# A change to a kernel

A Trainium2 kernel in Tile. Each change is traced through the code before it is run; then its result is given, and at the end why.

## The inputs

From the reference program:

~~~python
D_MODEL = 1024
BATCH = 1
SEQ = 512
DEPTH = 2
HEAD_DIM = 64
ROPE_THETA = 10000.0
RMS_EPS = 1e-6
NEG_INF = -1e30
FORCE_SCORE = 1e9
BAND_BLK = 128
DIL_GROUPS = ((128, 1), (512, 4), (2048, 16))
A_GROUPS = len(DIL_GROUPS)
A_HEADS = 4
A_WIDTH = A_GROUPS * A_HEADS * HEAD_DIM
A_OUT = A_HEADS * HEAD_DIM
NSA_HEADS = 8
NSA_KV = 2
NSA_REP = NSA_HEADS // NSA_KV
NSA_Q_WIDTH = NSA_HEADS * HEAD_DIM
NSA_KV_WIDTH = NSA_KV * HEAD_DIM
NSA_BRANCHES = 3
CMP_LEN = 32
CMP_STRIDE = 16
CMP_HID = 256
SEL_LEN = 64
SEL_TOPK = 16
SEL_QBLK = 64
WIN_LEN = 512
D_FF = 2816
CONV_W = 3
N_MOD = 6
IN_SIZES = (A_WIDTH, A_WIDTH, A_WIDTH, NSA_Q_WIDTH,
            NSA_KV_WIDTH, NSA_KV_WIDTH, NSA_KV_WIDTH, NSA_KV_WIDTH, NSA_KV_WIDTH, NSA_KV_WIDTH,
            NSA_HEADS * NSA_BRANCHES, D_MODEL, D_MODEL)
N_IN = sum(IN_SIZES)
kernel_name = 'hybrid_dilated_nsa_convffn_adaln_block'
_drawn_inputs = setup_inputs
def setup_inputs(seed: int = 0) -> dict:
    key = jax.random.key(seed)
    ks = jax.random.split(key, 24)
    f32 = jnp.float32
    D = D_MODEL
    def nrm(k, shape, std):
        return jax.random.normal(k, shape, f32) * std
    return {
        'x': nrm(ks[0], (BATCH, SEQ, D), 1.0),
        'c': nrm(ks[1], (BATCH, D), 1.0),
        'norm1_g': 1.0 + nrm(ks[2], (DEPTH, D), 0.02),
        'norm2_g': 1.0 + nrm(ks[3], (DEPTH, D), 0.02),
        'final_g': 1.0 + nrm(ks[4], (D,), 0.02),
        'w_mod': nrm(ks[5], (DEPTH, D, N_MOD * D), 0.5 * D ** -0.5),
        'b_mod': nrm(ks[6], (DEPTH, N_MOD * D), 0.01),
        'w_in': nrm(ks[7], (DEPTH, D, N_IN), D ** -0.5),
        'cmp_pe_k': nrm(ks[8], (DEPTH, CMP_LEN, HEAD_DIM), 0.1),
        'cmp_pe_v': nrm(ks[9], (DEPTH, CMP_LEN, HEAD_DIM), 0.1),
        'cmp_w1_k': nrm(ks[10], (DEPTH, CMP_LEN * HEAD_DIM, CMP_HID), (CMP_LEN * HEAD_DIM) ** -0.5),
        'cmp_w2_k': nrm(ks[11], (DEPTH, CMP_HID, HEAD_DIM), CMP_HID ** -0.5),
        'cmp_w1_v': nrm(ks[12], (DEPTH, CMP_LEN * HEAD_DIM, CMP_HID), (CMP_LEN * HEAD_DIM) ** -0.5),
        'cmp_w2_v': nrm(ks[13], (DEPTH, CMP_HID, HEAD_DIM), CMP_HID ** -0.5),
        'w_br_a': nrm(ks[14], (DEPTH, A_OUT, D), A_OUT ** -0.5),
        'w_br_b': nrm(ks[15], (DEPTH, NSA_Q_WIDTH, D), NSA_Q_WIDTH ** -0.5),
        'w_out': nrm(ks[16], (DEPTH, D, D), D ** -0.5),
        'w_up': nrm(ks[17], (DEPTH, D, 2 * D_FF), D ** -0.5),
        'conv_w': nrm(ks[18], (DEPTH, CONV_W, 2 * D_FF), 0.5),
        'conv_b': nrm(ks[19], (DEPTH, 2 * D_FF), 0.01),
        'w_down': nrm(ks[20], (DEPTH, D_FF, D), D_FF ** -0.5),
    }
def setup_inputs(seed=0):
    import zlib
    import numpy as np
    out = dict(_drawn_inputs(seed))
    spreads = {}
    factors = {'norm1_g': 8.0,
     'norm2_g': 8.0,
     'final_g': 2.875,
     'b_mod': 6.003,
     'cmp_pe_k': 8.0,
     'cmp_pe_v': 7.875,
     'cmp_w1_k': 4.229,
     'cmp_w2_k': 4.299,
     'conv_b': 8.0}
    for name, (base, spread) in spreads.items():
        noise = np.random.default_rng([zlib.crc32(name.encode()), seed]).standard_normal(out[name].shape)
        drawn = base * np.exp(spread * noise) if base else spread * noise
        out[name] = jnp.asarray(drawn.astype(out[name].dtype))
    for name, factor in factors.items():
        out[name] = (out[name] * factor).astype(out[name].dtype)
    return out
~~~

## The kernel

This version passes the check below. Parts that the changes do not touch are left out, as marked.

~~~python
from contextlib import ExitStack, contextmanager
from itertools import chain, zip_longest
import numpy as np
import concourse.bass as bass
import concourse.tile as tile
from concourse import mybir
from concourse._compat import with_exitstack
F32 = mybir.dt.float32
F32R = mybir.dt.float32r
AF = mybir.ActivationFunctionType
ALU = mybir.AluOpType
AX = mybir.AxisListType
P = 128
S = 512
D = 1024
NB = S // P
KD = D // P
DEPTH = 2
HD = 64
DFF = 2816
NF = DFF // P
NU = 2 * NF
NCMP = 31
NEG = -1e30
EPS = 1e-6
LATER = 0
FIRST_PE = 2
STEP_W = 1
GATE_AT = 10
GATE_STEP = 10
WARM = 256
C_TRI = 0
C_G0 = C_TRI + 512
C_G2 = C_G0 + 256
C_CM = C_G2 + P
C_VAL = C_CM + 4 * 32
C_COSN = C_VAL + 4
C_SINN = C_COSN + 256
C_COSP = C_SINN + 256
C_SINP = C_COSP + 256
C_END = C_SINP + 256
def shape_constants():
    t = np.zeros((P, C_END), np.float32)
    q = np.arange(P)[:, None]
    k = np.arange(P)[None, :]
    tri = np.where(k <= q, 0.0, NEG)
    t[:, C_TRI + 384:C_TRI + 512] = tri
    t[:, C_G0:C_G0 + P] = np.where(k >= q, 0.0, NEG)
    t[:, C_G0 + P:C_G0 + 2 * P] = tri
# ... lines 50 to 60 left out
    sin2 = np.concatenate([-sin, sin], 1)
    for src, nat, per in ((cos2, C_COSN, C_COSP), (sin2, C_SINN, C_SINP)):
        t[:, nat:nat + 256] = src.reshape(NB, P, HD).transpose(1, 0, 2).reshape(P, 256)
        t[:, per:per + 256] = src.reshape(P, NB, HD).reshape(P, 256)
    idn = np.concatenate([np.eye(P), np.ones((P, P))], 1).astype(np.float32)
    return {"consts": t, "idn": idn}
def part(gen, n, context):
    for i in range(n):
        with context():
            next(gen, None)
        if i % 2:
            yield
def together(*gens):
    gens = list(gens)
    while gens:
        for g in list(gens):
            if next(g, gens) is gens:
                gens.remove(g)
class Trunk:
    KEEP = dict(st=3, wh=2, wl=2, h=16, tmp=3)
    SLOTS = {
        "Y": dict(o=8, dq=12, cst=1),
        "AT": dict(a=14, v=4, p=8, pt=4, dk=6, mac=1, mss=3, z32=1, sig=1, sall=2, sw=2, sz=1, stN=1, stP=1,
                   s16=4, hid=1, hidT=1, zv=1, w2=1, vc=1, den=8, nm=8),
        "ME": dict(yy=20, m=16, gate=2, xn=6),
        "FF": dict(act=44, gate=2, wr=16),
        "ST": dict(macc=8, ms=20, prod=8, ws=16),
    }
    WIDE = ("wr", "ms", "macc", "ws")
    PBUFS = dict(mm=4, at=4)
    def __init__(self, ctx, tc, io, dbg=None):
        self.tc, self.nc, self.io, self.dbg = tc, tc.nc, io, dbg or {}
        self.keep = ctx.enter_context(tc.tile_pool(name="keep", bufs=1, side="right"))
        self.ps = ctx.enter_context(tc.tile_pool(name="ps", bufs=1, space=bass.MemoryType.PSUM))
        self.dr = ctx.enter_context(tc.tile_pool(name="dr", bufs=1, space=bass.MemoryType.DRAM))
        self.tags = {}
        self.n = 0
    @contextmanager
    def scope(self, name):
        with self.tc.tile_pool(name=name, bufs=1, side="left", reuse_waits="tile") as pool:
            old = dict(self.tags)
            for tag, n in self.SLOTS[name].items():
                self.tags[tag] = (pool, n // 2 if tag in self.WIDE else n)
            yield
            self.tags = old
    def t(self, tag, shape, dt=F32, bufs=None):
        self.n += 1
        pool, n = self.tags.get(tag, (self.keep, bufs or self.KEEP.get(tag)))
        return pool.tile(shape, dt, tag=tag, name=f"{tag}_{self.n}", bufs=n)
    def pt(self, tag, shape=None):
        self.n += 1
        return self.ps.tile(shape or [P, 512], F32, tag=tag, name=f"p{tag}_{self.n}", bufs=self.PBUFS[tag])
    def dump(self, name, ap):
        if name in self.dbg:
            self.nc.sync.dma_start(self.dbg[name], ap)
    def load_x(self, b, half):
        self.x[b, half] = self.t("h", [P, 512])
        self.nc.sync.dma_start(self.x[b, half], self.xd[b * P:(b + 1) * P, half * 512:half * 512 + 512])
    def setup(self):
        nc, io = self.nc, self.io
        c = self.t("idn", [P, 2 * P], bufs=1)
        crow = self.t("crow", [KD, P], bufs=1)
        nc.sync.dma_start(crow, io["c"].rearrange("l (k p) -> (l k) p", p=P))
        nc.sync.dma_start(c, io["idn"])
        self.ident = c[:, 0:P]
        self.ones = c[:, P:2 * P]
        rows = self.t("st", [P, 3, P])
        nc.sync.dma_start(rows[0:96, 0, :], io["b_mod"].rearrange("l (k p) -> (l k) p", p=P))
        nc.sync.dma_start(rows[96:112, 0, :], io["norm1_g"].rearrange("l (k p) -> (l k) p", p=P))
        nc.sync.dma_start(rows[112:128, 0, :], io["norm2_g"].rearrange("l (k p) -> (l k) p", p=P))
        self.xd = io["x"][0]
        self.x = {}
        for b in range(NB):
            for half in range(2):
                self.load_x(b, half)
        p0 = self.pt("at")
        nc.tensor.transpose(p0[:, 0:KD], crow, self.ident[0:KD, 0:KD])
        cc = self.t("cc", [P, KD], bufs=1)
# ... lines 139 to 145 left out
        nc.vector.memset(self.nhalf, -0.5)
        p1 = self.pt("at")
        nc.tensor.transpose(p1[:, 0:P], rows[:, 0, :], self.ident)
        vc = self.t("veccol", [P, P], bufs=1)
        nc.vector.tensor_copy(vc, p1[:, 0:P])
        self.bmc = lambda l, g, k, n: vc[:, l * 48 + g * KD + k:l * 48 + g * KD + k + n]
        self.ngc = lambda l, which, k, n: vc[:, 96 + 16 * which + 8 * l + k:96 + 16 * which + 8 * l + k + n]
    def setup_late(self):
        nc, io = self.nc, self.io
# ... lines 155 to 168 left out
        cols = self.t("cols", [P, 128 + 352], bufs=1)
        p1 = self.pt("at")
        nc.tensor.transpose(p1[:, 0:64], rows[0:64, 0, :], self.ident[0:64, 0:64])
        nc.tensor.transpose(p1[:, 64:128], rows[0:64, 1, :], self.ident[0:64, 0:64])
        p2 = self.pt("at")
        nc.tensor.transpose(p2[:, 0:128], rows[:, 2, :], self.ident)
        nc.tensor.transpose(p2[:, 128:256], rows[:, 3, :], self.ident)
        nc.tensor.transpose(p2[:, 256:352], rows[0:96, 4, :], self.ident[0:96, 0:96])
        nc.vector.tensor_copy(cols[:, 0:128], p1[:, 0:128])
        nc.vector.tensor_copy(cols[:, 128:480], p2[:, 0:352])
        self.pec = lambda s, l: cols[:, off["cmp_pe_" + s] + 16 * l:off["cmp_pe_" + s] + 16 * l + 16]
        self.pesw = lambda s, l: cols[:, 64 + off["cmp_pe_" + s] + 16 * l:64 + off["cmp_pe_" + s] + 16 * l + 16]
        self.cwc = lambda l, w, k: cols[:, 128 + (l * 3 + w) * NU + k:128 + (l * 3 + w) * NU + k + 1]
        self.cbc = lambda l, k: cols[:, 128 + 264 + l * NU + k:128 + 264 + l * NU + k + 1]
    def load_consts(self):
        self.cst = self.t("cst", [P, C_END])
        self.nc.sync.dma_start(self.cst, self.io["consts"])
    @contextmanager
    def later(self, on=True):
        if on:
            with self.tc.high_priority(offset=-LATER):
                yield
        else:
            yield
    def mod_sum(self, l, g, c0, n, tags, out, vector=True):
        nc, io = self.nc, self.io
        acc = self.t(tags[0], [P, n])
        out.append(acc)
        nk = min(KD, 1024 // n) if tags[1] in self.WIDE else 1
        for k0 in range(0, KD, nk):
            w = self.t(tags[1], [P, nk, n])
# ... lines 200 to 211 left out
    def mod_cols(self, acc, p):
        for j in range(p.shape[-1]):
            self.nc.tensor.matmul(p[:, j:j + 1], acc[:, j * P:(j + 1) * P], self.ones[:, 0:1], start=True, stop=True)
    def mod_part(self, l, g, c0, n, tags):
        acc = []
        yield from self.mod_sum(l, g, c0, n, tags, acc)
        p = self.pt("at")[:, 0:n // P]
        self.mod_cols(acc[0], p)
        return p, self.bmc(l, g, c0 // P, n // P)
    def first_mod(self, AB):
        nc, io = self.nc, self.io
        def sums(c0, n, out):
            tags = ("macc", "ms")
            for _ in zip(self.mod_sum(0, 1, c0, n, tags, out), self.mod_sum(0, 0, c0, n, tags, out, False)):
                yield
# ... lines 227 to 248 left out
        for i, (c0, n) in enumerate(chunks):
# ... lines 250 to 259 left out
            A, B = AB[0][:, k:k + m], AB[1][:, k:k + m]
# ... lines 261 to 268 left out
    def warm(self):
        p = self.pt("at")
        for b in range(NB):
            for half in range(2):
                self.nc.tensor.matmul(p[:, 0:WARM], self.ident, self.x[b, half][:, 0:WARM], start=True, stop=True)
    def mod_scale(self, l, which, A, c0, n, tags):
        nc = self.nc
        A = A[:, c0 // P:(c0 + n) // P]
        p, b = yield from self.mod_part(l, 3 * which + 1, c0, n, tags)
        nc.vector.tensor_tensor(A, p, b, op=ALU.add)
        nc.vector.scalar_tensor_tensor(A, A, 1.0, self.ngc(l, which, c0 // P, n // P), op0=ALU.add, op1=ALU.mult)
    def mod_shift(self, l, which, B, c0, n, tags):
        p, b = yield from self.mod_part(l, 3 * which, c0, n, tags)
        self.nc.vector.tensor_tensor(B[:, c0 // P:(c0 + n) // P], p, b, op=ALU.add)
    def mod_affine(self, l, which, AB, c0, n, tags):
        yield from self.mod_scale(l, which, AB[0], c0, n, tags)
        yield from self.mod_shift(l, which, AB[1], c0, n, tags)
    def new_AB(self):
        return self.t("modA", [P, KD], bufs=3), self.t("modB", [P, KD], bufs=3)
    def gate_row(self):
        self.n += 1
        return self.dr.tile([D], F32, tag="gd", name=f"gd{self.n}", bufs=2)
    def mod_gate(self, l, which, row, n, tags):
        nc = self.nc
        gc = self.t("gcol", [P, KD], bufs=2)
        for c0 in range(0, D, n):
            p, b = yield from self.mod_part(l, 3 * which + 2, c0, n, tags)
            nc.vector.tensor_tensor(gc[:, c0 // P:(c0 + n) // P], p, b, op=ALU.add)
        nc.sync.dma_start(row.rearrange("(k p) -> p k", p=P), gc)
    def row_bc(self, row, tag="gate"):
        out = []
        for half in range(2):
            g = self.t(tag, [P, 512])
            self.nc.sync.dma_start(g, row[half * 512:half * 512 + 512].partition_broadcast(P))
            out.append(g)
        return out
    def rstd(self, b, scratch):
        nc = self.nc
        ss = self.t("ss", [P, 2], bufs=4)
        for half in range(2):
            nc.scalar.activation(scratch[half], self.x[b, half], AF.Square, accum_out=ss[:, half:half + 1])
        nc.vector.tensor_tensor(ss[:, 0:1], ss[:, 0:1], ss[:, 1:2], op=ALU.add)
        nc.vector.tensor_scalar(ss[:, 0:1], ss[:, 0:1], 1.0 / D, EPS, op0=ALU.mult, op1=ALU.add)
        r = self.t("rs", [P, 1], bufs=4)
        nc.gpsimd.tensor_tensor(r, ss[:, 0:1], self.nhalf, op=ALU.pow)
        return r
    def norm_rows(self, blocks, tag):
        out = []
        for b in blocks:
            xn = [self.t(tag, [P, 512]) for _ in range(2)]
            r = self.rstd(b, xn)
            for half in range(2):
                self.nc.vector.tensor_scalar(xn[half], self.x[b, half], r, None, op0=ALU.mult)
            out.append(xn)
        return out
    def norm_chunk(self, xn, k, b0, AB, HL):
# ... lines 325 to 331 left out
        A, B = AB[0][:, k:k + 1], AB[1][:, k:k + 1]
# ... lines 333 to 336 left out
    def new_H(self):
        H = ([], [])
        for k in range(KD):
            for x in H:
                x.append(self.t("h", [P, S], F32R))
        return H
    def norm(self, AB, tag):
        xn = self.norm_rows((0, 1), tag)
        H = self.new_H()
        for k in range(6):
            self.norm_chunk(xn, k, 0, AB, H)
        xm = self.norm_rows((2, 3), tag)
        for k in (6, 7):
            self.norm_chunk(xn, k, 0, AB, H)
        for k in range(KD):
            self.norm_chunk(xm, k, 2, AB, H)
        return H
    def split(self, st, shape, tags=("wh", "wl")):
        hi = self.t(tags[0], shape, F32R)
        lo = self.t(tags[1], shape, F32R)
        self.nc.scalar.activation(hi, st, AF.Copy)
        self.nc.vector.tensor_sub(lo, st, hi.bitcast(F32))
        return hi, lo
    def w_tok(self, src, k0, nk, segs, N, tags=("wh", "wl")):
        st = self.t("st", [P, nk, N])
        off = 0
        for c0, c1 in segs:
            self.nc.sync.dma_start(st[:, :, off:off + c1 - c0],
                                   src[k0 * P:(k0 + nk) * P, c0:c1].rearrange("(k p) c -> p k c", p=P))
            off += c1 - c0
        return self.split(st, [P, nk, N], tags)
    def mm3(self, out, sh, sl, mh, ml, first, last):
        nc = self.nc
        nc.tensor.matmul(out, sh, mh, start=first, stop=False)
        nc.tensor.matmul(out, sh, ml, start=False, stop=False)
        nc.tensor.matmul(out, sl, mh, start=False, stop=last)
    def proj_steps(self, src, segs, H, evac, perm=False, tags="mm", resident=0, rtag=None, order=((0, 1), (2, 3)),
                   wtags=("wh", "wl"), ahead=False):
        N = sum(b - a for a, b in segs)
# ... lines 376 to 379 left out
        ps = [self.pt(tags) for _ in range(NB)]
        nk = len(H[0])
        def mm(b, k, w, e):
            s = slice(b, S, 4) if perm else slice(b * P, (b + 1) * P)
            self.mm3(ps[b][:, :N], H[0][k][:, s], H[1][k][:, s], w[0][:, e, :], w[1][:, e, :], k == 0, k == nk - 1)
# ... lines 385 to 405 left out
    def proj_tok(self, *args, **kw):
        for _ in self.proj_steps(*args, **kw):
            pass
    def proj_feat(self, src, c0, H, out):
        wh, wl = self.w_tok(src, 0, KD, [(c0, c0 + P)], P)
        for k in range(KD):
            self.mm3f(out, wh[:, k], wl[:, k], H[0][k], H[1][k], k == 0, k == KD - 1)
    def proj_feat_halves(self, src, cols, H, tags, nk=KD):
        ws = []
        for c0 in cols:
            parts = [self.w_tok(src, k0, nk, [(c0, c0 + P)], P, tags) for k0 in range(0, KD, nk)]
            ws.append([[w[e][:, k] for w in parts for k in range(nk)] for e in range(2)])
        ps = [self.pt("mm") for _ in cols]
        for half in range(2):
            s = slice(half * 256, half * 256 + 256)
            for (wh, wl), p in zip(ws, ps):
                for k in range(KD):
                    self.mm3f(p[:, s], wh[k], wl[k], H[0][k][:, s], H[1][k][:, s], k == 0, k == KD - 1)
        return ps
    def mm3f(self, out, wh, wl, hh, hl, first, last):
        nc = self.nc
        nc.tensor.matmul(out, wh, hh, start=first, stop=False)
        nc.tensor.matmul(out, wh, hl, start=False, stop=False)
        nc.tensor.matmul(out, wl, hh, start=False, stop=last)
    def rope_terms(self, a, m, src, cosc, sinc, b, nh):
        nc = self.nc
        co = self.cst[:, cosc + b * HD:cosc + (b + 1) * HD]
        si = self.cst[:, sinc + b * HD:sinc + (b + 1) * HD]
        s4 = src.rearrange("p (h u f) -> p h u f", u=2, f=32)
        si4 = si.rearrange("p (u f) -> p u f", u=2)[:, None, :, :].to_broadcast([P, nh, 2, 32])
        nc.vector.tensor_tensor(m.rearrange("p (h u f) -> p h u f", u=2, f=32), s4[:, :, ::-1, :], si4, op=ALU.mult)
        co3 = co[:, None, :].to_broadcast([P, nh, HD])
        nc.vector.tensor_tensor(a.rearrange("p (h f) -> p h f", f=HD), src.rearrange("p (h f) -> p h f", f=HD), co3, op=ALU.mult)
    def qs_pair(self, blocks, tag):
        nc = self.nc
        p = self.pt("at")
        for b in range(NB):
            nc.tensor.transpose(p[:, b * P:(b + 1) * P], blocks[b], self.ident)
        out = []
        for h in range(2):
            o = self.t(tag, [P, S], F32R)
            a, z = slice(h * 64, h * 64 + 64), slice(64 - h * 64, 128 - h * 64)
            nc.scalar.activation(o[a, :], p[a, :], AF.Copy)
            nc.vector.tensor_sub(o[z, :], p[a, :], o[a, :].bitcast(F32))
            out.append(o)
        return out
    def k_dup(self, blocks, tag):
        nc = self.nc
        p = self.pt("at")
        for b in range(NB):
            nc.tensor.transpose(p[:, b * P:(b + 1) * P], blocks[b].rearrange("p u d -> p (u d)"), self.ident)
        kh = self.t(tag, [P, S], F32R)
        kl = self.t(tag, [P, S], F32R)
        nc.scalar.activation(kh, p, AF.Copy)
        nc.vector.tensor_sub(kl, p, kh.bitcast(F32))
        return kh, kl
    def softmax_rows(self, ps, mask, pout, negm, den):
        nc = self.nc
        nc.vector.tensor_tensor_reduce(out=pout, in0=ps, in1=mask, scale=-0.125, scalar=3e38, op0=ALU.add, op1=ALU.min,
                                       accum_out=negm)
        nc.scalar.activation(pout, pout, AF.Exp, bias=negm, scale=-1.0, accum_out=den)
    def hilo(self, src, hi, lo, scale=1.0):
        nc = self.nc
        nc.scalar.activation(hi, src, AF.Copy, scale=scale)
        if scale == 1.0:
            nc.vector.tensor_sub(lo, src, hi.bitcast(F32))
        else:
            nc.vector.scalar_tensor_tensor(lo, src, scale, hi.bitcast(F32), op0=ALU.mult, op1=ALU.subtract)
    def dil_proj(self, l, H, g, **kw):
        nc, W = self.nc, self.io["w_in"][l]
        qk = [self.t("dq", [P, 512]) for b in range(NB)]
        kd = [self.t("dq", [P, 4, 2, HD]) for b in range(NB)]
        def ev(b, p):
            nc.scalar.activation(qk[b], p, AF.Copy)
            tmp = self.t("tmp", [P, 512])
            self.rope_terms(qk[b], tmp, qk[b], C_COSP if g else C_COSN, C_SINP if g else C_SINN, b, 8)
            x, m = (z[:, 256:].rearrange("p (h f) -> p h f", f=HD)[:, :, None, :].to_broadcast([P, 4, 2, HD]) for z in (qk[b], tmp))
            nc.gpsimd.tensor_tensor(kd[b], x, m, op=ALU.add)
            nc.vector.tensor_add(qk[b][:, 0:256], qk[b][:, 0:256], tmp[:, 0:256])
        return qk, kd, self.proj_steps(W, [(256 * g, 256 * g + 256), (768 + 256 * g, 1024 + 256 * g)], H, ev, perm=g > 0, **kw)
    def dil_heads(self, g, qk, kd, V, out):
        nc, cst = self.nc, self.cst
        st = self.stN if g == 0 else self.stP[:, :, g - 1, :]
        qs, pps, pos = {}, {}, {}
        def probs(h):
            if h % 2 == 0:
                qs[h], qs[h + 1] = self.qs_pair([qk[b][:, h * HD:(h + 2) * HD] for b in range(NB)], "dk")
            kh, kl = self.k_dup([kd[b][:, h] for b in range(NB)], "dk")
            q = qs.pop(h)
            pps[h] = []
            if g == 0:
                for bb in range(2):
                    p = self.pt("at", [P, 2, 256])
                    pp = self.t("p", [P, 2, 256])
                    for e in range(2):
                        b = 2 * bb + e
                        c0 = P if b == 0 else 0
                        ks = slice((b - 1) * P + c0, (b + 1) * P)
                        nc.tensor.matmul(p[:, e, c0:], q[:, b * P:(b + 1) * P], kh[:, ks], start=True, stop=False)
                        nc.tensor.matmul(p[:, e, c0:], q[:, b * P:(b + 1) * P], kl[:, ks], start=False, stop=True)
                    for e in range(2):
                        b = 2 * bb + e
                        c0 = P if b == 0 else 0
                        self.softmax_rows(p[:, e, c0:], cst[:, C_G0 + c0:C_G0 + 256], pp[:, e, c0:],
                                          st[:, b, h:h + 1], st[:, b, 4 + h:5 + h])
                    pps[h].append(pp)
            else:
                p = self.pt("at", [P, NB, P])
                pp = self.t("p", [P, NB, P])
                for b in range(NB):
                    s = slice(b * P, (b + 1) * P)
                    nc.tensor.matmul(p[:, b], q[:, s], kh[:, s], start=True, stop=False)
                    nc.tensor.matmul(p[:, b], q[:, s], kl[:, s], start=False, stop=True)
                mask = cst[:, C_TRI + 384:C_TRI + 512] if g == 1 else cst[:, C_G2:C_G2 + P]
                for b in range(NB):
                    self.softmax_rows(p[:, b], mask, pp[:, b], st[:, b, h:h + 1], st[:, b, 4 + h:5 + h])
                pps[h].append(pp)
# ... lines 523 to 568 left out
    def values0(self, l, H):
        nc = self.nc
        V0 = [v[:, e] for v in (self.t("v", [P, 2, 256]) for _ in range(2)) for e in range(2)]
        sig = self.t("sig", [P, NB, 24], bufs=1)
        def ev(b, p):
            nc.scalar.activation(sig[:, b, :], p[:, 256:280], AF.Tanh, scale=0.5)
            nc.scalar.activation(V0[b], p[:, 0:256], AF.Copy)
        yield V0
        yield from self.proj_steps(self.io["w_in"][l], [(1536, 1792), (3584, 3608)], H, ev, ahead=True)
        nc.vector.tensor_scalar(sig, sig, 1.0, 0.5, op0=ALU.add, op1=ALU.mult)
        self.sg = sig.rearrange("p b (h r) -> p b h r", r=3)
    def values12(self, l, H):
        V12 = [self.t("v", [P, 512]) for b in range(NB)]
        yield [v[:, 0:256] for v in V12], [v[:, 256:512] for v in V12]
        yield from self.proj_steps(self.io["w_in"][l], [(1792, 2304)], H,
                                   lambda b, p: self.nc.scalar.activation(V12[b], p, AF.Copy), perm=True)
    def dil_combine(self, l, O):
        nc = self.nc
        sd = self.dr.tile([S, 24], F32, tag="sd", name=f"sd{l}", bufs=1)
        nc.sync.dma_start(sd[:, 0:8].rearrange("(i p) c -> p i c", p=P), self.stN)
        nc.sync.dma_start(sd[:, 8:24].rearrange("(p b) c -> p b c", b=NB), self.stP.rearrange("p b g c -> p b (g c)"))
        Wt = []
        for view in (sd.rearrange("(i p) c -> p i c", p=P), sd.rearrange("(p b) c -> p b c", b=NB)):
            st = self.t("sall", [P, NB, 24], bufs=2)
            nc.sync.dma_start(st, view)
            sv = st.rearrange("p b (g s h) -> p b g s h", g=3, s=2)
            mn = self.t("s16", [P, NB, 4], bufs=4)
            nc.vector.tensor_tensor(mn, sv[:, :, 0, 0, :], sv[:, :, 1, 0, :], op=ALU.min)
            nc.vector.tensor_tensor(mn, mn, sv[:, :, 2, 0, :], op=ALU.min)
            e = self.t("sw", [P, NB, 3, 4], bufs=2)
            nc.vector.tensor_tensor(e, mn[:, :, None, :].to_broadcast([P, NB, 3, 4]), sv[:, :, :, 0, :], op=ALU.subtract)
            nc.scalar.activation(e, e, AF.Exp)
            z = self.t("sz", [P, NB, 3, 4], bufs=1)
            nc.vector.tensor_tensor(z, e, sv[:, :, :, 1, :], op=ALU.mult)
            zs = self.t("s16", [P, NB, 4], bufs=4)
            nc.vector.tensor_tensor(zs, z[:, :, 0, :], z[:, :, 1, :], op=ALU.add)
            nc.vector.tensor_tensor(zs, zs, z[:, :, 2, :], op=ALU.add)
            nc.vector.reciprocal(zs, zs)
            nc.vector.tensor_tensor(e, e, zs[:, :, None, :].to_broadcast([P, NB, 3, 4]), op=ALU.mult)
            Wt.append(e)
        y = [self.t("o", [P, S]) for c in range(2)]
        for hp in range(2):
            for g in range(3):
                w = Wt[min(g, 1)][:, :, g, 2 * hp:2 * hp + 2, None].to_broadcast([P, NB, 2, HD])
                nc.vector.tensor_tensor(O[g][hp], O[g][hp], w, op=ALU.mult)
            nc.vector.tensor_add(O[1][hp], O[1][hp], O[2][hp])
            pn, pp = self.pt("at"), self.pt("at", [P, NB, P])
            for b in range(NB):
                nc.tensor.transpose(pn[:, b * P:(b + 1) * P], O[0][hp][:, b].rearrange("p u d -> p (u d)"), self.ident)
                nc.tensor.transpose(pp[:, b], O[1][hp][:, b].rearrange("p u d -> p (u d)"), self.ident)
            yn = self.t("tmp", [P, 512])
            nc.scalar.activation(yn, pn, AF.Copy)
            nc.vector.tensor_tensor(y[hp].rearrange("p (i b) -> p b i", b=NB), pp, yn.rearrange("p (i b) -> p b i", b=NB), op=ALU.add)
        return y
    def cmp_proj(self, l, H, tags):
        return self.proj_feat_halves(self.io["w_in"][l], (2816, 2944), H, tags)
    def cmp_steps(self, l, H, ps, wtags):
        w = [self.w_tok(self.io["w_in"][l], 0, 2, [(2816, 3072)], 256, wtags)]
        yield
        for k0 in range(0, KD, 2):
            wh, wl = w.pop()
            if k0 + 2 < KD:
                w.append(self.w_tok(self.io["w_in"][l], k0 + 2, 2, [(2816, 3072)], 256, wtags))
            for k in (k0, k0 + 1):
                for m, p in enumerate(ps):
                    c = slice(m * P, (m + 1) * P)
                    self.mm3f(p, wh[:, k - k0, c], wl[:, k - k0, c], H[0][k], H[1][k], k == 0, k == KD - 1)
            yield
    def cmp_blocks(self, l, ps):
        nc = self.nc
        T2 = {}
# ... lines 640 to 651 left out
    def compress(self, l, T2, KC):
        nc, io = self.nc, self.io
        for which in "kv":
# ... lines 655 to 676 left out
            if which == "k":
                for c in range(2):
                    nc.tensor.matmul(po[:, 0:62], w2[:, c].rearrange("p u d -> p (u d)"), hT[:, c], start=c == 0, stop=c == 1)
                KC["k"] = self.t("z32", [P, 2, 31], bufs=1)
                nc.vector.tensor_copy(KC["k"], po[:, 0:62].rearrange("p (g n) -> p g n", g=2))
            else:
                for g in range(2):
                    for c in range(2):
# ... lines 685 to 691 left out
            yield
    def nsa_keys(self, l, H, V, kd):
        nc = self.nc
        for b in range(NB):
            V.append(self.t("a", [P, 2, 2, P], F32R))
        for g in range(2):
            for bb in range(2):
                kd[g, bb] = self.t("dq", [P, 2, 2, 2, HD])
        def ev(b, p):
            kk = self.t("tmp", [P, 256])
            v = p.rearrange("p (r s c) -> p r s c", r=2, s=2)
            nc.scalar.activation(kk.rearrange("p (r c) -> p r c", r=2), v[:, :, 0, :], AF.Copy)
            vv = v[:, :, 1, :].rearrange("p r (g d) -> p r g d", g=2)
            nc.scalar.activation(V[b][:, :, :, 0:HD], vv, AF.Copy)
            nc.vector.tensor_sub(V[b][:, :, :, HD:P], vv, V[b][:, :, :, 0:HD].bitcast(F32))
            tmp = self.t("tmp", [P, 512])[:, 0:256]
            self.rope_terms(kk, tmp, kk, C_COSN, C_SINN, b, 4)
            for g in range(2):
                x, m = (z.rearrange("p (r g d) -> p r g d", r=2, g=2)[:, :, g, None, :].to_broadcast([P, 2, 2, HD]) for z in (kk, tmp))
                nc.gpsimd.tensor_tensor(kd[g, b // 2][:, b % 2], x, m, op=ALU.add)
        yield from self.proj_steps(self.io["w_in"][l], [(3072, 3584)], H, ev)
    def nsa_queries(self, l, H, KC, qr, PC):
        nc, cst, sg = self.nc, self.cst, self.sg
        qn = [self.t("dq", [P, 512]) for b in range(NB)]
        for g in range(2):
            for bb in range(2):
                qr[g, bb] = self.t("dq", [P, 2, 256])
        def ev(b, p):
            nc.scalar.activation(qn[b], p, AF.Copy)
            t, m = self.t("tmp", [P, 512]), self.t("tmp", [P, 512])
            self.rope_terms(t, m, qn[b], C_COSN, C_SINN, b, 8)
            for g in range(2):
                c = slice(g * 256, g * 256 + 256)
                nc.vector.tensor_tensor(qr[g, b // 2][:, b % 2], t[:, c], m[:, c], op=ALU.add)
        KZ = []
        for g in range(2):
            z = self.t("p", [P, 4, 4, 32])
            nc.gpsimd.memset(z, 0.0)
            for h in range(4):
                nc.gpsimd.tensor_copy(z[:, h, h, 0:31], KC["k"][:, g])
            kz = [self.t("p", [P, 4, P], F32R) for _ in range(2)]
            self.hilo(z.rearrange("p a h n -> p a (h n)"), *kz)
            KZ.append(kz)
        yield from self.proj_steps(self.io["w_in"][l], [(2304, 2816)], H, ev)
        for g in range(2):
            ps = self.pt("at")
            for hp in range(2):
                qs = self.qs_pair([qn[b][:, (2 * g + hp) * P:(2 * g + hp + 1) * P] for b in range(NB)], "dk")
                for u in range(2):
                    h = 2 * hp + u
                    for e in range(2):
                        nc.tensor.matmul(ps, KZ[g][e][:, h], qs[u], start=h + e == 0, stop=h + e == 4)
            st = self.t("tmp", [P, S])
            nc.scalar.activation(st, ps, AF.Copy)
            p = self.pt("at", [P, NB, 4, 32])
            for b in range(NB):
                nc.tensor.transpose(p[:, b].rearrange("p h n -> p (h n)"), st[:, b * P:(b + 1) * P], self.ident)
            pc = self.t("a", [P, NB, 4, 32])
            cm = cst[:, C_CM:C_CM + 128].rearrange("p (b n) -> p b n", b=4)[:, :, None, :].to_broadcast([P, NB, 4, 32])
            nc.vector.tensor_tensor(pc, p, cm, op=ALU.add)
            mx = self.t("s16", [P, NB, 4])
            nc.vector.tensor_reduce(mx, pc, op=ALU.max, axis=AX.X)
            nc.vector.tensor_tensor(pc, pc, mx[:, :, :, None].to_broadcast([P, NB, 4, 32]), op=ALU.subtract)
            nc.scalar.activation(pc, pc, AF.Exp, scale=0.125)
            den = self.t("s16", [P, NB, 4])
            nc.vector.tensor_reduce(den, pc, op=ALU.add, axis=AX.X)
            nc.vector.reciprocal(den, den)
            nc.vector.tensor_tensor(den, den, sg[:, :, 4 * g:4 * g + 4, 0], op=ALU.mult)
            nc.vector.tensor_tensor(den, den, cst[:, C_VAL:C_VAL + 4, None].to_broadcast([P, NB, 4]), op=ALU.mult)
            nc.vector.tensor_tensor(pc, pc, den[:, :, :, None].to_broadcast([P, NB, 4, 32]), op=ALU.mult)
            PC.append(pc)
            yield
    def nsa(self, KC, V, kd, qr, PC, y):
        nc, cst, sg = self.nc, self.cst, self.sg
        KT, QS, OP = {}, {}, {}
        def prep(g):
            for r in range(2):
                KT[g, r] = self.k_dup([kd[g, b // 2][:, b % 2, r] for b in range(NB)], "a")
            QS[g] = []
            for hp in range(2):
                QS[g] += self.qs_pair([qr[g, b // 2][:, b % 2, hp * P:(hp + 1) * P] for b in range(NB)], "a")
            for c in range(2):
                y.append(self.t("o", [P, S]))
        def probs(g, i, r, out):
            n = P * (i + 1)
            tri = cst[:, C_TRI + 512 - n:C_TRI + 512]
            den = self.t("den", [P, 4])
            kh, kl = KT[g, r]
            for h in range(4):
                p = self.pt("at")
                q = QS[g][h][:, i * P:(i + 1) * P]
                nc.tensor.matmul(p[:, :n], q, kh[:, :n], start=True, stop=False)
                nc.tensor.matmul(p[:, :n], q, kl[:, :n], start=False, stop=True)
                pp = self.t("p", [P, 512])
                nm = self.t("nm", [P, 1])
                self.softmax_rows(p[:, :n], tri, pp[:, :n], nm, den[:, h:h + 1])
                out.append(pp)
                yield
            w = self.t("den", [P, 4])
            nc.vector.reciprocal(w, den)
            nc.vector.tensor_tensor(w, w, sg[:, i, 4 * g:4 * g + 4, 1 + r], op=ALU.mult)
            for h in range(4):
                nc.vector.tensor_scalar(out[h][:, :n], out[h][:, :n], w[:, h:h + 1], None, op0=ALU.mult)
        def pv(o, src, v, rows, first, last):
            p = self.pt("at")
            for h in range(4):
                nc.tensor.transpose(p[rows, h * P:(h + 1) * P], src(h), self.ident)
            th, tl = self.t("pt", [P, 512], F32R), self.t("pt", [P, 512], F32R)
            self.hilo(p[rows], th[rows], tl[rows])
            nc.tensor.matmul(o, v, th[rows], start=first, stop=False)
            nc.tensor.matmul(o, v, tl[rows], start=False, stop=last)
        def values(g, i, r, Ps):
            if r == 0:
                OP[g, i] = self.pt("at")
            o = OP[g, i]
            for j in range(i + 1):
                pv(o, lambda h: Ps[h][:, j * P:(j + 1) * P], V[j][:, r, g, :], slice(0, P), r + j == 0, False)
                yield
            if r == 0:
                return
            pv(o, lambda h: PC[g][:, i, h, :], KC["v"][:, g, :], slice(0, 32), False, True)
            ol = self.t("tmp", [P, 512])
            nc.scalar.activation(ol[0:64, :], o[64:128, :], AF.Copy)
            o4 = o.rearrange("p (c u q) -> p c u q", c=2, u=2)
            l4 = ol.rearrange("p (c u q) -> p c u q", c=2, u=2)
            for c in range(2):
                for u in range(2):
                    nc.vector.tensor_tensor(y[2 * g + c][u * 64:u * 64 + 64, i * P:(i + 1) * P], o4[0:64, c, u, :],
                                            l4[0:64, c, u, :], op=ALU.add)
            yield
        before = iter(())
        for g in range(2):
            prep(g)
            for i in range(NB):
                for r in range(2):
                    Ps = []
                    for _ in zip_longest(probs(g, i, r, Ps), before):
                        yield STEP_W + i
                    before = values(g, i, r, Ps)
        for _ in before:
            yield STEP_W + i
    def gates(self, l, H, G):
        W = self.io["w_in"][l]
        for m in range(KD):
            for c0 in (3608, 4632):
                pg = self.pt("mm")
                self.proj_feat(W, c0 + m * P, H, pg)
                sg = self.t("dq", [P, S])
                self.nc.scalar.activation(sg, pg, AF.Tanh, scale=0.5)
                G.append(sg)
                yield
    def merge(self, l, G, yA, yB):
        nc, io = self.nc, self.io
        M = ([], [])
        Y = []
        for ys in (yA, yB):
            hl = ([], [])
            for y in ys:
                hi, lo = self.t("yy", [P, S], F32R), self.t("yy", [P, S], F32R)
                self.hilo(y, hi, lo)
                hl[0].append(hi)
                hl[1].append(lo)
            Y.append(hl)
        for m2 in range(4):
            wa = self.w_tok(io["w_br_a"][l], 0, 2, [(m2 * 256, m2 * 256 + 256)], 256)
            wb = self.w_tok(io["w_br_b"][l], 0, 4, [(m2 * 256, m2 * 256 + 256)], 256)
            for m in (2 * m2, 2 * m2 + 1):
                cs = slice((m % 2) * P, (m % 2 + 1) * P)
                parts = []
                for x, w in ((0, wa), (1, wb)):
                    py = self.pt("at")
                    nk = len(Y[x][0])
                    for k in range(nk):
                        self.mm3f(py, w[0][:, k, cs], w[1][:, k, cs], Y[x][0][k], Y[x][1][k], k == 0, k == nk - 1)
                    sg = G[2 * m + x]
                    nc.vector.scalar_tensor_tensor(sg, sg, 1.0, py, op0=ALU.add, op1=ALU.mult)
                    parts.append(sg)
                nc.vector.tensor_add(parts[0], parts[0], parts[1])
                hi, lo = self.t("m", [P, S], F32R), self.t("m", [P, S], F32R)
                self.hilo(parts[0], hi, lo, 0.5)
                M[0].append(hi)
                M[1].append(lo)
        return M
    def residual(self, src, Hs, row, rtag, spill=True):
        nc = self.nc
        new = self.dr.tile([S, D], F32, tag="xd", name=f"xd_{self.n}", bufs=2) if spill else None
        for b in range(NB):
            for half in range(2):
                self.load_x(b, half)
        gate = []
        for half in range(2):
            cs = slice(half * 512, half * 512 + 512)
            def ev(b, p):
                if not gate:
                    gate.extend(self.row_bc(row))
                t = self.t("tmp", [P, 512])
                nc.vector.tensor_tensor(t, p, gate[half], op=ALU.mult)
                x = self.x[b, half]
                nc.vector.tensor_add(x, x, t)
                if spill:
                    nc.sync.dma_start(new[b * P:(b + 1) * P, cs], x)
            yield from self.proj_steps(src, [(half * 512, half * 512 + 512)], Hs, ev, tags=("mm", "at")[half],
                                       resident=8 * half, rtag=rtag,
                                       order=((0, 1), (2, 3)) if spill else ((0,), (1,), (2,), (3,)))
        self.xd = new
    def ffn_early(self, l, H):
        cols = (0, NF, 1, NF + 1)
        return dict(zip(cols, self.proj_feat_halves(self.io["w_up"][l], [c * P for c in cols], H, ("yy", "yy"), 4)))
    def ffn(self, l, H, act, early):
        nc, io = self.nc, self.io
        W = io["w_up"][l]
        for j in range(NF):
            u2 = self.t("wr", [P, 2, S])
            for e, col in enumerate((j, NF + j)):
                p = early.get(col)
                if p is None:
                    p = self.pt("mm")
                    self.proj_feat(W, col * P, H, p)
                u = u2[:, e]
# ... lines 911 to 923 left out
    def run(self):
        nc, io = self.nc, self.io
        self.setup()
        AB = self.new_AB()
        for l in range(DEPTH):
            with self.scope("Y"):
                if l == 0:
                    with self.scope("ST"):
                        xn = self.norm_rows(range(NB), "dq")
                        H = self.new_H()
                        sw = ("ws", "ws")
                        d0 = self.dil_proj(l, H, 0, wtags=sw, ahead=True)
                        pc = [self.pt("at") for _ in range(2)]
                        c0 = self.cmp_steps(l, H, pc, sw)
                        T2 = None
                        mod = self.first_mod(AB)
# ... lines 940 to 943 left out
                        for k in mod:
                            self.norm_chunk(xn, k, 0, AB, H)
                            if k % 2:
                                next(d0[2])
                                next(c0)
                            if k == 6:
                                self.load_consts()
                                self.setup_late()
                else:
                    T2 = self.cmp_blocks(l, pc)
                    d0 = self.dil_proj(l, H, 0)
# ... lines 955 to 957 left out
                with self.scope("AT"):
                    self.stN, self.stP = self.t("stN", [P, NB, 8]), self.t("stP", [P, NB, 2, 8])
                    low = ("mac", "mss")
                    v0 = self.values0(l, H)
                    V0 = next(v0)
                    next(v0)
                    together(d0[2])
                    together(v0)
                    T2 = T2 or self.cmp_blocks(l, pc)
                    gate1, ABn = self.gate_row(), self.new_AB()
                    mods = chain(self.mod_gate(l, 0, gate1, 512, low), *(self.mod_affine(l, 1, ABn, c0, 512, low) for c0 in (0, 512)))
                    d1 = self.dil_proj(l, H, 1)
                    O0, O1, O2, KC, VN, kd, qr, PC, G, yB = [], [], [], {}, [], {}, {}, [], [], []
                    together(self.dil_heads(0, *d0[:2], V0, O0), d1[2], part(mods, 16, self.later))
                    v12 = self.values12(l, H)
                    V1, V2 = next(v12)
                    together(v12, self.compress(l, T2, KC), part(mods, 16, self.later))
                    AB = ABn
                    d2 = self.dil_proj(l, H, 2)
                    together(self.dil_heads(1, *d1[:2], V1, O1), d2[2], part(mods, 16, self.later))
                    together(mods)
                    together(self.dil_heads(2, *d2[:2], V2, O2), self.nsa_keys(l, H, VN, kd))
                    together(self.nsa_queries(l, H, KC, qr, PC))
                    yA = self.dil_combine(l, (O0, O1, O2))
                    gates, due = self.gates(l, H, G), 0
                    for size in self.nsa(KC, VN, kd, qr, PC, yB):
                        due += size
                        while due >= GATE_AT:
                            due -= GATE_STEP
                            next(gates, None)
                    together(gates)
                with self.scope("ME"):
                    M = self.merge(l, G, yA, yB)
                    together(self.residual(io["w_out"][l], M, gate1, "yy"))
                    H = self.norm(AB, "xn")
                    early = self.ffn_early(l, H)
            if l == 0 and "x1" in self.dbg:
                for b in range(NB):
                    for hf in range(2):
                        nc.sync.dma_start(self.dbg["x1"][b * P:(b + 1) * P, hf * 512:hf * 512 + 512], self.x[b, hf])
            with self.scope("FF"):
                act = ([], [])
                gate2 = self.gate_row()
                mods = [self.mod_gate(l, 1, gate2, 1024, ("wr", "wr"))]
                if l + 1 < DEPTH:
                    AB = self.new_AB()
                    mods.append(self.mod_affine(l + 1, 0, AB, 0, 1024, ("wr", "wr")))
                together(self.ffn(l, H, act, early), chain(*mods))
                together(self.residual(io["w_down"][l], act, gate2, "wr", l + 1 < DEPTH))
                if l + 1 < DEPTH:
                    H = self.norm(AB, "act")
                    pc = self.cmp_proj(l + 1, H, ("wr", "wr"))
                else:
                    fg = self.row_bc(io["final_g"], "act")
                    for b in range(NB):
# ... lines 1013 to 1017 left out
@with_exitstack
def trunk_kernel(ctx: ExitStack, tc: tile.TileContext, io, dbg=None):
    Trunk(ctx, tc, io, dbg).run()
_INS = ["x", "c", "norm1_g", "norm2_g", "final_g", "w_mod", "b_mod", "w_in", "cmp_pe_k", "cmp_pe_v",
        "cmp_w1_k", "cmp_w2_k", "cmp_w1_v", "cmp_w2_v", "w_br_a", "w_br_b", "w_out", "w_up",
        "conv_w", "conv_b", "w_down"]
def kernel(**inputs):
# ... lines 1025 to 1028 left out
    for name in _INS:
        a = np.ascontiguousarray(inputs[name])
        arrays[f"in_{name}_dram"] = a
        io[name] = nc.dram_tensor(f"in_{name}_dram", a.shape, mybir.dt.from_np(a.dtype), kind="ExternalInput").ap()
    for name, a in shape_constants().items():
        arrays[f"{name}_dram"] = a
        io[name] = nc.dram_tensor(f"{name}_dram", a.shape, F32, kind="ExternalInput").ap()
    io["out"] = nc.dram_tensor("out_0_dram", (1, S, D), F32, kind="ExternalOutput").ap()
    with tile.TileContext(nc) as tc:
        trunk_kernel(tc, io)
    r = _run(nc, [arrays], core_ids=[0])
    return r.results[0]["out_0_dram"]
~~~

## The check

Each version is built for the chip and then run in the instruction-level simulator with its race detector on. The run must end, and the outputs must be finite and agree with the reference within bounds. A version can fail by a data race, a semaphore race, a deadlock, NaN or inf, wrong values, a read of memory that it has not written, or a refusal by the build. The simulator fills memory that was never written with NaN and refuses most reads of bytes that still belong to an earlier tile. Tile gives a tile its slot at its first write; tiles of one tag take their slots in the order in which the code first writes them, while other ready work may be reordered; a deadlock over slots is found when the kernel is built. The race detector takes semaphore waits and drains, with what follows from them, as order. Queue order serves between TensorE's matmuls and transposes, except in the row-tile case below; on another engine it does not order a compute instruction's write after an earlier compute instruction's read, whatever the distance. It also counts as data races, when nothing orders them, two engines on one PSUM bank and 32-partition quadrant, reads included; two matmuls from different row tiles of one tiling mode into one bank and quadrant; and two Pool instructions in which different Q7 cores both read or both write the same 16 partitions, the cores being counted from each operand's start partition. A wait on an engine's compute instruction covers its earlier compute instructions. Most reads of SBUF or PSUM bytes last written under another tensor's name are refused, padding included.

## Change 1, to the kernel above

~~~diff
--- before.py
+++ after.py
@@ -25,6 +25,7 @@
 EPS = 1e-6
 LATER = 0
 FIRST_PE = 2
+NSA_MM = 2
 STEP_W = 1
 GATE_AT = 10
 GATE_STEP = 10
@@ -87,14 +88,15 @@
         "ST": dict(macc=8, ms=20, prod=8, ws=16),
     }
     WIDE = ("wr", "ms", "macc", "ws")
-    PBUFS = dict(mm=4, at=4)
     def __init__(self, ctx, tc, io, dbg=None):
         self.tc, self.nc, self.io, self.dbg = tc, tc.nc, io, dbg or {}
-        self.keep = ctx.enter_context(tc.tile_pool(name="keep", bufs=1, side="right"))
-        self.ps = ctx.enter_context(tc.tile_pool(name="ps", bufs=1, space=bass.MemoryType.PSUM))
-        self.dr = ctx.enter_context(tc.tile_pool(name="dr", bufs=1, space=bass.MemoryType.DRAM))
         self.tags = {}
         self.n = 0
+        self.keep = ctx.enter_context(tc.tile_pool(name="keep", bufs=1, side="right"))
+        self.ps = None
+        self.psum(4)
+        ctx.callback(lambda: self.ps.close())
+        self.dr = ctx.enter_context(tc.tile_pool(name="dr", bufs=1, space=bass.MemoryType.DRAM))
     @contextmanager
     def scope(self, name):
         with self.tc.tile_pool(name=name, bufs=1, side="left", reuse_waits="tile") as pool:
@@ -107,9 +109,16 @@
         self.n += 1
         pool, n = self.tags.get(tag, (self.keep, bufs or self.KEEP.get(tag)))
         return pool.tile(shape, dt, tag=tag, name=f"{tag}_{self.n}", bufs=n)
+    def psum(self, n):
+        if self.ps:
+            self.ps.close()
+        self.n += 1
+        self.ps = ExitStack()
+        self.psp = self.ps.enter_context(self.tc.tile_pool(name=f"ps{self.n}", bufs=1, space=bass.MemoryType.PSUM, reuse_waits="tile"))
+        self.PBUFS = dict(mm=n, at=8 - n)
     def pt(self, tag, shape=None):
         self.n += 1
-        return self.ps.tile(shape or [P, 512], F32, tag=tag, name=f"p{tag}_{self.n}", bufs=self.PBUFS[tag])
+        return self.psp.tile(shape or [P, 512], F32, tag=tag, name=f"p{tag}_{self.n}", bufs=self.PBUFS[tag])
     def dump(self, name, ap):
         if name in self.dbg:
             self.nc.sync.dma_start(self.dbg[name], ap)
@@ -979,6 +988,7 @@
                     together(self.dil_heads(2, *d2[:2], V2, O2), self.nsa_keys(l, H, VN, kd))
                     together(self.nsa_queries(l, H, KC, qr, PC))
                     yA = self.dil_combine(l, (O0, O1, O2))
+                    self.psum(NSA_MM)
                     gates, due = self.gates(l, H, G), 0
                     for size in self.nsa(KC, VN, kd, qr, PC, yB):
                         due += size
@@ -986,6 +996,7 @@
                             due -= GATE_STEP
                             next(gates, None)
                     together(gates)
+                    self.psum(4)
                 with self.scope("ME"):
                     M = self.merge(l, G, yA, yB)
                     together(self.residual(io["w_out"][l], M, gate1, "yy"))
~~~

### Trace

1. Hunks in order.
 - `NSA_MM = 2` is a new constant.
 - `__init__`: `self.tags` and `self.n` move up. The PSUM pool now comes from `psum(4)`, a callback closes it, and the class-level `PBUFS` is gone.
 - `psum(n)` closes the old PSUM pool, opens another with `reuse_waits="tile"`, and sets `mm=n, at=8-n`.
 - `pt` draws from `self.psp`.
 - `run`: `self.psum(NSA_MM)` comes after `dil_combine`, and `self.psum(4)` after `together(gates)`.
 - The tags touched are `mm` and `at`. No shape or index changes.

2. Construction. `psum` does `self.n += 1`, and `self.n = 0` now stands above the call. `self.ps = None` makes the first `if self.ps` false. Later it is an ExitStack, which has neither length nor bool, so it is true and gets closed. `ExitStack` is imported. At the end the exit order is `dr`, then the callback closing PSUM, then `keep`. `PBUFS` is set on the instance before the first `pt`. This place closes.

3. Space. A default tile [P, 512] F32 is 2048 bytes per partition, one bank. 4+4, 2+6 and 4+4 each make 8 banks, and PSUM has 8. Each old pool is closed before the next opens. It fits.

4. Is any PSUM tile held across the first switch?
 - `pc` is taken by `cmp_blocks` before `d1` (body left out), and `T2` is its result.
 - `d0`, `v0`, `v12`, `d1` and `d2` are all exhausted by `together`, and `together(mods)` drains the modulation parts.
 - `nsa_queries` leaves `PC` and `qr`, which are SBUF.
 - `dil_combine` returns `y` in tag `o`, also SBUF.
 - Across the second switch `nsa` leaves `yB` in `o`, and `gates` leaves `G` in `dq`.
 No printed handle to a closed pool is used again.

5. The `at` side inside `nsa`. `OP[g, i]` is held over the values of r = 0 and r = 1, while `probs` and `pv` take one short-lived tile each. For i = 3 there is one held tile plus transients, in 6 slots instead of 4. There is more room, and every accumulation starts with `start=True` (`r + j == 0`). This closes.

6. The `mm` side inside the new region. Only `gates` takes `mm`: `pg = self.pt("mm")`, one per step, eight contraction chunks, then `activation(sg, pg, AF.Tanh)`. One tile at a time suggests 2 slots suffice. That holds only if each `pg` can be evacuated, so the destination must be counted.

7. Destination: `sg = self.t("dq", [P, S])`. The tag `dq` belongs to scope "Y" with `dq=12`, and "AT" does not override it. It is not in `WIDE`, so it has 12 slots. `gates` runs m = 0..7 over two columns, which is 16 tiles. All are kept in `G` and read only in `merge` (`sg = G[2 * m + x]`). So G[0..11] fill the 12 slots once `qn`, `kd` and `qr` are released. G[12..15] need slots that only `merge` releases.

8. How does the code before the change get through that? Gate 12's Tanh waits for one of G[0..11] to be released. Its matmuls need only an `mm` slot and weights. With `mm=4`, gates 12, 13, 14 and 15 put their products in four `mm` banks and wait there, four being exactly 16 - 12. All gate matmuls finish, so the weight slots come free. `merge` then loads its own weights, its m = 0 trip consumes G[0] and G[1], and the Tanh of gates 12 and 13 follow. The 12 slots and the passing version agree, with no spare bank.

9. The same run with `mm=2`.
 - Gates 0..11: each `pg` is evacuated to a `dq` slot and its bank returned.
 - Gate 12: the matmuls fill one `mm` bank, and the Tanh waits for a `dq` slot.
 - Gate 13: the second bank, and its Tanh waits too.
 - Gate 14: its `pg` has no bank. The first matmul waits for gate 12's `pg` to be released, which is gate 12's Tanh.

10. Can `merge` run ahead to break the wait? Its trip m2 = 0 does `wa = self.w_tok(...)`, whose `split` writes `wh` and `wl`. Those are the same keep tags that `proj_feat` uses through `w_tok`, with `wh=2, wl=2`. Tiles of one tag are first written in code order. So the `wh` of gates 14 and 15 come before `wa`. After gates 12 and 13 finish their matmuls, gates 14 and 15 take both `wh` slots. `wa` needs gate 14's `wh` released, and that comes only after gate 14's last matmul.

11. The cycle: gate 14 matmuls -> an `mm` slot -> gate 12's (or 13's) Tanh -> a `dq` slot -> release of G[0] or another G -> `merge` product with `py` -> `wa` in `wh` -> release of gate 14's `wh` -> gate 14 matmuls. Every G is released only in `merge`, so no other G opens it.

12. Could the later `psum(4)` supply banks? Gate 14's `pg` is created in `proj_feat`'s caller while `PBUFS["mm"]` is 2, since `together(gates)` stands before `self.psum(4)`. It belongs to the two-slot pool. The new pool serves only tiles requested afterwards. `nsa` needs no `mm`, and the six `at` slots are another tag. Reordering ready work does not help either, as none of the instructions in step 11 is ready.

13. Does the pace `GATE_AT`/`GATE_STEP` matter? It decides where gates interleave with `nsa`, but all 16 gates precede `merge` in code whatever the pace. The cycle is independent of it.

14. The remaining region after `psum(4)`: `residual` takes four `mm` or `at` tiles, and `ffn_early` holds four `mm`. With 4 and 4 these counts match the earlier version, so nothing new arises there. Bank handover between pools is by Tile's tile-wise waits.

15. Weighing: the pool switching itself closes at each place, its riskiest part being banks reused across pools. The slot count does not close. Two `mm` banks cannot park the four gate products beyond the 12 `dq` slots, and merge's weights queue behind the stuck gates. This occurs on every schedule in layer 0, before any simulation. The forecast is that the build reports a deadlock over slots.

Verdict before the run: it deadlocks (chance of passing: 4 in 100).

### Result

The version deadlocked.

~~~text
DeadlockException: Deadlock detected!
Tile h_1178_4839 (needed by I-4840, InstDMACopy from kernel.py::127) is waiting for a slot of tag 'h' of pool 'keep' (bufs=16); all of that tag's slots are held by h_38_154, h_39_155, h_40_156, h_41_157, h_42_158, h_43_159, h_44_160, h_45_161, h_46_162, h_47_163, h_48_164, h_49_165, h_50_166, h_51_167, h_52_168, h_53_169.
Tile dq_1030_4232 (needed by I-4233, InstActivation from kernel.py::849) is waiting for a slot of tag 'dq' of pool 'Y' (bufs=12); all of that tag's slots are held by dq_1002_4130, dq_674_2946, dq_707_3062, dq_732_3153, dq_762_3262, dq_784_3346, dq_801_3415, dq_828_3517, dq_845_3586, dq_920_3832, dq_953_3948, dq_978_4039.
Tile wh_1123_4576 (needed by I-4578, InstActivation from kernel.py::366) is waiting for a slot of tag 'wh' of pool 'keep' (bufs=2); all of that tag's slots are held by wh_1072_4375, wh_1089_4444.
Tile pmm_1070_4372 (needed by I-4379, InstMatmult from kernel.py::436) is waiting for a slot of tag 'mm' of pool 'ps616' (bufs=2); all of that tag's slots are held by pmm_1026_4201, pmm_1043_4270.
Tile st_1139_4646 (needed by I-4647, InstDMACopy from kernel.py::373) is waiting for a slot of tag 'st' of pool 'keep' (bufs=3); all of that tag's slots are held by st_1122_4574, st_1125_4580, st_1136_4640.
If the tiles on a line above must be live at the same time, raise bufs= for their tag or give some of them another tag.
  line 1048, in kernel: with tile.TileContext(nc) as tc:
~~~

## Trying a fix

Steps 9 to 11 found it. In the message pmm_1070 waits on pmm_1026 and pmm_1043 in ps616, dq_1030 on twelve slots, wh_1123 on wh_1072 and wh_1089. A repair must give the last four gates four banks; two more dq slots would cost 4 KiB per partition.

~~~diff
--- before.py
+++ after.py
@@ -993,9 +993,9 @@
                     for size in self.nsa(KC, VN, kd, qr, PC, yB):
                         due += size
-                        while due >= GATE_AT:
+                        while due >= GATE_AT and len(G) < 12:
                             due -= GATE_STEP
                             next(gates, None)
+                    self.psum(4)
                     together(gates)
-                    self.psum(4)
                 with self.scope("ME"):
                     M = self.merge(l, G, yA, yB)
~~~

Inside nsa only gates 0 to 11 run, each with a dq slot. Gates 12 to 15 take their banks after psum(4), so four products can wait there while merge takes at banks and frees G[0]. The new mm banks may wait for late nsa tiles, which need neither mm nor wh. SBUF totals stay as they were. The risk left is the bank handover between PSUM pools, which the deadlock kept from being simulated. Chance of passing: 85 in 100.

The patched version passed the check.

The run confirms that the build now orders every instruction and that the bank handover between the PSUM pools passes the simulator; the version was not run on a chip. The patch cures the fault. It gives up placing gates 12 to 15 between the steps of `nsa` in the code, and they use four `mm` banks instead of two. Four banks are not the only repair, although the try says that a repair must give them: with two more `dq` slots, gates 12 and 13 would be evacuated and two `mm` banks could park gates 14 and 15. Those slots must fit in SBUF.

## Why change 1 failed

The deciding rule comes from the check's text: tiles of one tag are first written in the order of the code, so the weights of `merge` cannot pass those of a gate that has no bank. Before the change, `mm=4` protected these lines: it held exactly the 16 - 12 = 4 products that `dq` could not take, with no bank to spare, and so let the last gate matmuls finish.

On a chip. The build stops while the instructions are being ordered, so no program exists and nothing reaches a chip.

The trace in hindsight. Steps 7 to 11 decided it, and they hold. The result settles the question in step 10 of whether `merge` could run ahead: it could not. It also bears out step 12, since the bank that is missing belongs to the two-slot pool and the later `psum(4)` gives it nothing. The patched version turns that around by asking for the last four banks after `psum(4)`. Step 4 leaned on the left-out body of `cmp_blocks` for `pc`, but the finding does not rest on it. The hand-over of banks between pools in step 14 was left to Tile; the first build stopped too early to test it, and the patched version, which keeps the switching of pools, passed.

To carry over. When a change shrinks a PSUM tag, count how many results that tag was parking for a full SBUF tag, and follow which shared weight slots the stuck matmuls hold against the only consumer that could free them.
